# A change to a kernel

A Trainium2 kernel in raw Bass. Each change is traced through the code before it is run; then its result is given, and at the end why.

## The inputs

From the reference program:

~~~python
D_MODEL = 1024
BATCH = 1
SEQ = 512
DEPTH = 2
N_MIXERS = 2
N_POOL_GROUPS = 4
POOL_GROUP = D_MODEL // N_POOL_GROUPS
POOL_WINDOWS = (2, 4, 8, 16)
N_HEADS = 16
QK_NOPE = 64
QK_ROPE = 32
V_HEAD = 64
Q_LORA = D_MODEL // 4
KV_LORA = D_MODEL // 8
ROPE_THETA = 10000.0
D_FF = 11 * D_MODEL // 4
Q_BLOCK = 128
EPS = 1e-6
N_MOD = 9
N_POOL_LAYERS = (DEPTH + 1) // 2
N_MLA_LAYERS = DEPTH // 2
ATTN_SCALE = (QK_NOPE + QK_ROPE) ** -0.5
HEAD_DIM = 64
SB_HEADS = 8
SB_WIDTH = SB_HEADS * HEAD_DIM
NSA_HEADS = 8
NSA_KV_HEADS = 2
NSA_GROUP = NSA_HEADS // NSA_KV_HEADS
NSA_WIDTH = NSA_HEADS * HEAD_DIM
NSA_KV_WIDTH = NSA_KV_HEADS * HEAD_DIM
NSA_BRANCHES = 3
CMP_LEN = 32
CMP_STRIDE = 16
CMP_HIDDEN = 256
SEL_BLOCK = 64
SEL_TOP_N = 8
WINDOW = 512
NORM_EPS = 1e-6
FORCED_BONUS = 1e4
NEG_INF = -1e30
N_IN = 4 * SB_WIDTH + NSA_WIDTH + 6 * NSA_KV_WIDTH + NSA_BRANCHES * NSA_HEADS + NSA_WIDTH + 2 * D_MODEL
_drawn_inputs = setup_inputs
def setup_inputs(seed=0):
    out = dict(first_inputs(seed))
    for name, value in second_inputs(seed + 1).items():
        if name != "x":
            out[name + "_2"] = value
    return out
def setup_inputs(seed=0):
    import zlib
    import numpy as np
    out = dict(_drawn_inputs(seed))
    spreads = {}
    factors = {'pool_b': 3.956,
     'mla_q_norm': 6.183,
     'norm_g_2': 8.0,
     'q_norm_g_2': 8.0,
     'k_norm_g_2': 8.0,
     'cmp_pe_2': 8.0,
     'cmp_b1_2': 8.0}
    for name, (base, spread) in spreads.items():
        noise = np.random.default_rng([zlib.crc32(name.encode()), seed]).standard_normal(out[name].shape)
        drawn = base * np.exp(spread * noise) if base else spread * noise
        out[name] = __import__('jax').numpy.asarray(drawn.astype(out[name].dtype))
    for name, factor in factors.items():
        out[name] = (out[name] * factor).astype(out[name].dtype)
    return out
~~~

## The kernel

This version passes the check below. Parts that the changes do not touch are left out, as marked.

~~~python
from contextlib import ExitStack
import numpy as np
import concourse.bass as bass
from concourse import mybir
ALU = mybir.AluOpType
ACT = mybir.ActivationFunctionType
AXX = mybir.AxisListType.X
F32 = mybir.dt.float32
F32R = mybir.dt.float32r
I32 = mybir.dt.int32
P = 128
D = 1024
S = 512
# ... lines 14 to 30 left out
        self.sem, self.values, self.planned, self.given = sem, {}, 0, 0
# ... lines 32 to 39 left out
    def at(self, label):
        return self.values[label]
    def give(self, instruction, label):
        self.given += 1
        assert self.values[label] == self.given, (label, self.values[label], self.given)
        instruction.then_inc(self.sem, 1)
# ... lines 46 to 50 left out
        self.tile, self.sem, self.count, self.free = tile, sem, 0, None
# ... lines 52 to 54 left out
class Chain:
    def __init__(self, engine, sem):
        self.engine, self.sem, self.n = engine, sem, 0
    def link(self, instruction):
        instruction.then_inc(self.sem, 1)
        self.n += 1
    def sync(self):
        self.engine.wait_ge(self.sem, self.n)
# ... lines 63 to 67 left out
        self.at, self.n = {}, 0
    def add(self, name, n):
        self.at[name] = self.n
# ... lines 71 to 81 left out
def kernel_program(nc, stream, ada, xT, params, consts, constsr, pool_band, mla_rope, rope_cst,
                   pos, w2, held, out, NU):
    col = param_columns()
    with ExitStack() as ctx:
        top = [(nc.sbuf_base + 63) // 64 * 64]
        def at(name, shape, dt=F32):
            size = 4 * int(np.prod(shape[1:]))
            made = nc.alloc_sbuf_tensor_at(name, shape, dt, offset=top[0])
            top[0] += (size + 31) // 32 * 32
            return made
        x_base = top[0]
        X = at("X", [P, NC, S])
        keys_hi = nc.alloc_sbuf_tensor_at("keys_hi", [P, 2, 2, S], F32R, offset=x_base)
        keys_lo = nc.alloc_sbuf_tensor_at("keys_lo", [P, 2, 2, S], F32R, offset=x_base + 16 * S)
# ... lines 96 to 106 left out
        tb = at("tb", [P, 2, S])
# ... lines 108 to 178 left out
        psum = ctx.enter_context(nc.psum_tensor("psum", [P, 8, S], F32))
# ... lines 180 to 205 left out
        spread = Signal(sem("spread"))
# ... lines 207 to 209 left out
        scaled = Signal(sem("scaled"))
        part_hi = Signal(sem("part_hi"))
        h_ready = Signal(sem("h_ready"))
# ... lines 213 to 372 left out
        def low_gpsimd(pool, u):
            pool.wait_ge(hi_ready, u + 1)
            pool.tensor_tensor(w_lo[:, u % RING], source[u][0], w_hi[:, u % RING].bitcast(F32),
                               ALU.subtract).then_inc(lo_ready, 1)
# ... lines 377 to 385 left out
        def three_passes(pe, dst, weights, moving, first=True, last=True, skip=False):
            n, total = 0, 3 * len(weights)
            for wi, mi in ((0, 0), (1, 0), (0, 1)):
                for w, m in zip(weights, moving):
                    mm = pe.matmul(dst, w[wi], m[mi], start=(first and n == 0),
                                   stop=(last and n == total - 1), skip_group_check=skip)
                    n += 1
            return mm
# ... lines 394 to 401 left out
        def dense_first(pe, L, u, g, units, lag=4):
            for k in range(NC + lag):
                if k < NC:
                    pe.wait_ge(h_ready.sem, h_ready.at((L, k)))
# ... lines 406 to 446 left out
        def full_act(act, L, sources):
            for c, (src, wait) in enumerate(sources):
# ... lines 449 to 466 left out
        def pre_act(act, L, shift=None, between=None):
            for c in range(NC):
                act.wait_ge(scaled.sem, scaled.at((L, c)))
# ... lines 470 to 479 left out
        def scale_dve(dve, L, c, columns):
            if c >= 2:
                dve.wait_ge(h_ready.sem, h_ready.at((L, c - 2)))
# ... lines 483 to 500 left out
        def pre_dve(dve, L, columns, shift=None):
# ... lines 502 to 507 left out
        def post_chunk_act(act, L, n, g, y, scale=1.0 / 32, bias=0.0):
# ... lines 509 to 680 left out
        def ada_rows(dve, j, acc, ks):
            for k in ks:
# ... lines 683 to 685 left out
                src = ada_raw[:, k % 2]
# ... lines 687 to 1091 left out
        def pool_pe(pe, L):
            u, g = own[L, "u"], own[L, "g"]
            for group in range(4):
# ... lines 1095 to 1097 left out
                pe.wait_ge(h_ready.sem, h_ready.at((L, 2 * group + 1)))
# ... lines 1099 to 1110 left out
            pe.wait_ge(h_ready.sem, h_ready.at((L, "band")))
            for c in range(NC):
# ... lines 1113 to 1117 left out
                for t in range(4):
# ... lines 1119 to 1121 left out
                    for z in (z_hi, z_lo):
                        mm = pe.matmul(bank(g + c)[:, q0:q1], z[:, t, feat],
                                       band_hi[:, kind, c // 2, b0:b0 + q1 - q0],
                                       start=(t == 0 and z is z_hi), stop=(t == 3 and z is z_lo),
                                       skip_group_check=True)
# ... lines 1127 to 1133 left out
        def pool_act(act, L, before):
# ... lines 1135 to 1147 left out
            act.wait_ge(scaled.sem, scaled.at((L, "columns")))
# ... lines 1149 to 1180 left out
        def softmax_pe(pe, L, A, extra):
            last = 4 * A["tasks"]
# ... lines 1183 to 1218 left out
        def values_pe(pe, L, A, t, passes):
            g, first, final, dst = A["group"](t)
# ... lines 1221 to 1234 left out
        def softmax_act(act, L, A, extra):
            last = 4 * A["tasks"]
            def hi(k):
                t, i = divmod(k, 4)
                act.wait_ge(turned.sem, turned.at((L, k)))
# ... lines 1240 to 1247 left out
            for k in range(last):
# ... lines 1249 to 1251 left out
                if k >= 2:
                    act.wait_ge(turned.sem, turned.at((L, k - 2)))
# ... lines 1254 to 1262 left out
        def softmax_dve(dve, order, L, A, extra):
            last = 4 * A["tasks"]
# ... lines 1265 to 1306 left out
        turned = Signal(sem("turned"))
# ... lines 1308 to 1451 left out
        ROPE_ROWS = {0: (64, 64), 1: (32, 32), 2: (96, 64), 3: (0, 32)}
        def mla_extra(L):
# ... lines 1454 to 1473 left out
            def high(act, kind, p):
# ... lines 1475 to 1477 left out
                if kind == "q":
                    for t in (2 * p, 2 * p + 1):
                        src, to = ROPE_ROWS[t % 4]
                        for a, b in ((qt_hi, qr_hi), (qt_lo, qr_lo)):
                            act.dma_start(a[to:to + 32, t % 4].bitcast(F32), b[src:src + 32, t // 4].bitcast(F32)).then_inc(rope_moved[p % 2], 16)
# ... lines 1483 to 1540 left out
        def mla_pe(pe, L):
# ... lines 1542 to 1554 left out
            pe.wait_ge(h_ready.sem, h_ready.at((L, "cq", 1)))
# ... lines 1556 to 1562 left out
            for r in range(4):
                pe.wait_ge(evac.sem, evac.at(("g", g + r)))
                if r:
                    pe.wait_ge(scaled.sem, scaled.at((L, "rot", r - 2 if r >= 2 else "k")))
# ... lines 1567 to 1570 left out
            pe.wait_ge(h_ready.sem, h_ready.at((L, "rot", 3)))
# ... lines 1572 to 1583 left out
        def split_value_act(act, label, src, hi, factor=1.0):
            act.wait_ge(scaled.sem, scaled.at(label))
            part_hi.give(act.activation(hi, src, ACT.Copy, scale=factor), label)
        def split_value_dve(dve, label, src, hi, lo):
            dve.wait_ge(part_hi.sem, part_hi.at(label))
            h_ready.give(dve.tensor_tensor(lo, src, hi.bitcast(F32), ALU.subtract), label)
        def mla_act(act, order, L):
            u, g = own[L, "u"], own[L, "g"]
            def zeros(c):
                tile = (qt_hi, qt_lo, kt_hi, kt_lo)[c // 2]
                rows, first = ((slice(96, 128), 0), (slice(0, 32), 1))[c % 2]
                act.activation(tile[rows, first:4:2], ones[rows, 0:1].unsqueeze(2).broadcast_to((32, 2, S)), ACT.Copy, scale=0.0)
            pre_act(act, L, 12, between=zeros)
            for tile in (vt_hi, vt_lo):
                op = act.activation(tile[:, :, :, 1, :].rearrange("p a b n -> p (a b) n"),
                                    ones[:, 0:1].unsqueeze(2).broadcast_to((P, 8, 64)), ACT.Copy, scale=0.0)
# ... lines 1600 to 1610 left out
            for c in range(2):
                split_value_act(act, (L, "cq", c), ta[:, c], cq_hi[:, c])
            split_value_act(act, (L, "kv"), tb[:, 0], kv_hi[:])
            act.wait_ge(scaled.sem, scaled.at((L, "rot", "k")))
            for rows, first in ((slice(64, 96), 0), (slice(32, 64), 1)):
                op = act.activation(kt_hi[rows, first:4:2], tb[rows, 1:2].broadcast_to((32, 2, S)), ACT.Copy)
# ... lines 1617 to 1620 left out
            for r in range(4):
                split_value_act(act, (L, "rot", r), tb[:, r % 2], qr_hi[:, r])
# ... lines 1623 to 1633 left out
        def rotate_dve(dve, order, label, src, cos, sin, swapped, dst):
            order.step(dve.tensor_tensor(dst, src, cos, ALU.mult))
            dve.wait_ge(sums.sem, sums.at(label))
            order.step(dve.tensor_tensor(std[:, :dst.shape[1]], swapped, sin, ALU.mult))
            scaled.give(dve.tensor_tensor(dst, dst, std[:, :dst.shape[1]], ALU.add), label)
        def mla_dve(dve, order, L):
# ... lines 1640 to 1650 left out
            for c in range(2):
                scaled.give(dve.scalar_tensor_tensor(out=ta[:, c], in0=lat[:, c], scalar=par[:, qn + c:qn + c + 1],
                                                     in1=psum[:, 6], op0=ALU.mult, op1=ALU.mult), (L, "cq", c))
            dve.wait_ge(spread.sem, spread.at((L, "nkv")))
            scaled.give(dve.scalar_tensor_tensor(out=tb[:, 0], in0=lat[:, 2], scalar=par[:, kn:kn + 1],
                                                 in1=psum[:, 5], op0=ALU.mult, op1=ALU.mult), (L, "kv"))
            for c in range(2):
                split_value_dve(dve, (L, "cq", c), ta[:, c], cq_hi[:, c], cq_lo[:, c])
            split_value_dve(dve, (L, "kv"), tb[:, 0], kv_hi[:], kv_lo[:])
            dve.wait_ge(stage_loaded, own[L, "loaded"])
            rotate_dve(dve, order, (L, "rot", "k"), lat[:, 3], mrope[:, 0], mrope[:, 1], psum[:, 4], tb[:, 1])
            dve.wait_ge(part_hi.sem, part_hi.at((L, "rot", "k")))
            for rows, first in ((slice(64, 96), 0), (slice(32, 64), 1)):
                op = dve.tensor_tensor(kt_lo[rows, first:4:2], tb[rows, 1:2].broadcast_to((32, 2, S)),
                                       kt_hi[rows, first:4:2].bitcast(F32), ALU.subtract)
            h_ready.give(op, (L, "rot", "k"))
# ... lines 1667 to 1670 left out
            def by_cosine(r):
                dve.wait_ge(evac.sem, evac.at(("g", g + r)))
                dve.wait_ge(h_ready.sem, h_ready.at((L, "rot", r - 2 if r >= 2 else "k")))
                order.link(dve.tensor_tensor(tb[:, r % 2], rotary(r), mrope[:, 0], ALU.mult))
            def by_sine(r):
                dve.wait_ge(sums.sem, sums.at((L, "rot", r)))
                order.step(dve.tensor_tensor((std, rstd)[r % 2][:], psum[:, ROTARY_BANKS[r % 2]], mrope[:, 1],
                                             ALU.mult))
                scaled.give(dve.tensor_tensor(tb[:, r % 2], tb[:, r % 2], (std, rstd)[r % 2][:], ALU.add),
                            (L, "rot", r))
            for first in (0, 2):
# ... lines 1682 to 1685 left out
                for r in (first, first + 1):
                    split_value_dve(dve, (L, "rot", r), tb[:, r % 2], qr_hi[:, r], qr_lo[:, r])
# ... lines 1688 to 1732 left out
        nq_hi = at("nq_hi", [P, 4, S], F32R)
        q_lo_base = top[0]
        nq_lo = at("nq_lo", [P, 4, S], F32R)
        after_q = top[0]
        rotated_k = at("rotated_k", [P, 2, S])
        kc_hi = at("kc_hi", [P, 2, 32], F32R)
        kc_lo = at("kc_lo", [P, 2, 32], F32R)
# ... lines 1740 to 1753 left out
        vc_hi = at("vc_hi", [P, 3, 64], F32R)
        vc_lo = at("vc_lo", [P, 3, 64], F32R)
        rc = at("rc", [P, 6])
        halves = at("halves", [P, 24])
        pn_base = top[0]
        pn = at("pn", [P, 2, S])
        pt_base = top[0]
# ... lines 1761 to 1766 stand in the diff
        inv_hi = shared("inv_hi", std_base, [P, S], F32R)
        inv_lo = shared("inv_lo", rstd_base, [P, S], F32R)
        pick = shared("pick", zb_base + 4 * S, [P, 12 * 64], F32R)
        nf = at("nf", [P, 6, S])
        zk = at("zk", [P, 2, 2, S // 2])
        top[0] = pt_base
        pt1 = [[at("pt1_hi", [P, 13, P], F32R), at("pt1_lo", [P, 13, P], F32R)]]
# ... lines 1774 to 1824 left out
        def plan_hybrid(l):
# ... lines 1826 to 1858 left out
            for h in range(8):
                if h % 2 == 0:
                    prod.plan(("sb", L, h))
                else:
# ... lines 1863 to 1866 left out
                    h_ready.plan((L, "ya", h // 2))
# ... lines 1868 to 1917 left out
            scaled.plan((L, "vc"), (L, "angle", 0), (L, "angle", 1), (L, "f", 0), (L, "f", 1))
            part_hi.plan((L, "pick"), (L, "f", 0), (L, "f", 1), (L, "inv"))
            h_ready.plan((L, "f", 0), (L, "f", 1), (L, "inv"))
            for n in range(2):
                scaled.plan((L, "rot", n))
            scaled.plan((L, "gates"))
            for n in range(2, ITEMS):
                scaled.plan((L, "rot", n))
            scaled.plan((L, "xn", 6), (L, "rot", 6))
            for n in range(7):
                part_hi.plan((L, "rot", n))
                h_ready.plan((L, "rot", n))
# ... lines 1930 to 1932 left out
            def plan_values(t):
                if t % 6 == 5:
# ... lines 1935 to 1938 left out
                    h_ready.plan((L, "yb", t // 6))
# ... lines 1940 to 1971 left out
        def natural_pe(pe, u, g, per_unit, width, units_of, between=None):
            for m in range(units_of):
# ... lines 1974 to 1978 left out
                for t in range(4):
# ... lines 1980 to 1982 left out
                    mm = three_passes(
# ... lines 1984 to 1986 left out
                        first=(m == 0), last=(m == units_of - 1))
# ... lines 1988 to 1990 left out
        def sb_blocks(L, m):
            h, e = divmod(m, 2)
            if e == 0:
                return [(3, slice(3 * P, S), 4 + h % 2, 0), (2, slice(2 * P, S), 4 + h % 2, P)]
            g = own[L, "sbg", 0] + h // 2 + (2 if h % 2 else 0)
            return [(1, slice(P, S), 6 + h % 2, 0), (0, slice(0, S), g % 4, 0)]
        def sb_spans(L, m):
            blocks_of = sb_blocks(L, m)
            if m % 2 == 0:
                return [(psum[:, blocks_of[0][2], 0:3 * P], slice(0, 3 * P))]
            return [(psum[:, b, 0:S - j * P], slice(SB_AT[j], SB_AT[j] + S - j * P)) for j, _, b, _ in blocks_of]
        def sb_all(m):
            return slice(0, 3 * P) if m % 2 == 0 else slice(3 * P, SB_ALL)
        def sb_keys(pair):
            if pair < 2:
                return ka[:, pair, 0], ka[:, pair, 1]
            return keys_hi[:, :, pair % 2], keys_lo[:, :, pair % 2]
        def sb_pe(pe, L):
            def z(m):
# ... lines 2010 to 2017 left out
                for j, q, b, at_ in sb_blocks(L, m):
                    keys = slice(j * P, (j + 1) * P)
                    three_passes(pe, psum[:, b, at_:at_ + S - j * P],
                                 [(k_hi[:, h % 2, keys], k_lo[:, h % 2, keys])],
                                 [(ya_hi[:, h // 2, q], ya_lo[:, h // 2, q])],
                                 first=(at_ == 0), last=False, skip=True)
                    mm = pe.matmul(psum[:, b, at_:at_ + P], crr[:, R_IDENT], crr[:, R_STRICT_T], start=False,
                                   stop=True, skip_group_check=True)
                zs.give(mm, (L, m))
            def accumulate(m):
                pe.wait_ge(softplus.sem, softplus.at((L, m)))
                for j, q, b, at_ in sb_blocks(L, m):
                    for jj in range(j, 4):
                        dst = psum[:, b, at_ + (jj - j) * P:at_ + S - j * P]
                        for part in (sp_hi, sp_lo):
                            mm = pe.matmul(dst, crr[:, R_NEGTRI if jj == j else R_NEGONES],
                                           part[:, m // 2 % 2, SB_AT[jj]:SB_AT[jj] + S - jj * P],
                                           start=False, stop=True, skip_group_check=True)
                exponent.give(mm, (L, m))
            def values(h):
# ... lines 2038 to 2042 left out
                for wi, mi in ((0, 0), (1, 0), (0, 1)):
                    for j in range(4):
                        v = (va_hi, va_lo)[wi][:, j, h // 2, h % 2:h % 2 + 2, :].rearrange("p a n -> p (a n)")
                        span = slice(SB_AT[j], SB_AT[j] + S - j * P)
                        mm = pe.matmul(bank(g)[:, j * P:S], v, weights_low(h, span) if mi else wt_hi[h % 2][:, span],
                                       start=(n == 0 and h % 2 == 0), stop=(n == 11 and h % 2 == 1),
                                       skip_group_check=True)
# ... lines 2050 to 2059 left out
        def sb_act(act, order, L):
            def exps(m):
                if m < 16:
# ... lines 2063 to 2065 left out
                    for src, to in sb_spans(L, m):
                        order.link(act.activation(sb_t[:, to], src, ACT.Abs))
                    order.sync()
                    order.link(act.activation(sb_t[:, sb_all(m)], sb_t[:, sb_all(m)], ACT.Exp, scale=-1.0))
# ... lines 2070 to 2073 left out
            def weigh(m):
# ... lines 2075 to 2078 left out
                for n, (src, to) in enumerate(spans):
                    op = act.activation(sb_w[:, to], src, ACT.Exp)
                    if n + 1 < len(spans):
                        order.link(op)
# ... lines 2083 to 2097 left out
        def sb_out_act(act, L, p):
            act.wait_ge(evac.sem, evac.at(("g", own[L, "sbg", p])))
            part_hi.give(act.activation(ya_hi[:, p], rstd[:], ACT.Copy), (L, "ya", p))
        def sb_dve(dve, order, L):
            def softpluses(m):
# ... lines 2103 to 2105 left out
                for src, to in sb_spans(L, m):
                    order.link(dve.scalar_tensor_tensor(out=sb_t[:, to], in0=src, scalar=0.0,
# ... lines 2108 to 2111 left out
                softplus.give(dve.tensor_tensor(lo, t, hi.bitcast(F32), ALU.subtract), (L, m))
            def split_weights(m):
# ... lines 2114 to 2119 left out
                if m % 4 == 3:
                    spans = [slice(spans[0].start, WT_LAST), slice(WT_LAST, SB_ALL)]
                for n, span in enumerate(spans):
                    op = dve.tensor_tensor(weights_low(h, span), sb_w[:, span], wt_hi[h % 2][:, span].bitcast(F32),
                                           ALU.subtract)
                    if n + 1 < len(spans):
                        order.link(op)
                weights_lo.give(op, (L, m))
            def out(p, phase):
                g = own[L, "sbg", p]
                if phase == 0:
                    dve.wait_ge(prod.sem, prod.at(("g", g)))
                    if p:
                        dve.wait_ge(h_ready.sem, h_ready.at((L, "ya", p - 1)))
                    dve.wait_ge(value.sem, value.at((L, "za", p)))
                    evac.give(dve.tensor_tensor(rstd[:], bank(g), za[:, p], ALU.mult), ("g", g))
                else:
                    dve.wait_ge(part_hi.sem, part_hi.at((L, "ya", p)))
                    h_ready.give(dve.tensor_tensor(ya_lo[:, p], rstd[:], ya_hi[:, p].bitcast(F32),
                                                   ALU.subtract), (L, "ya", p))
# ... lines 2140 to 2150 left out
        def nsa_attention(l):
            L = ("hy", l)
            def parts(t):
                return t // 6, t % 6 // 3, t % 3
            def run(pe, t, i, dst):
                c, side, b = parts(t)
                if t == 2 and i == 0:
                    pe.wait_ge(h_ready.sem, h_ready.at((L, "rot", 6)))
                    pe.wait_ge(evac.sem, evac.at(("g", own[L, "gb"] + G_W[1])))
                q = slice(i * P, (i + 1) * P)
# ... lines 2161 to 2168 stand in the diff
                return pe.matmul(dst, crr[:, R_IDENT], crr[:, R_NEG31, 32 * i:32 * i + 32],
                                 start=False, stop=True, skip_group_check=True)
            def values(t, j):
                c, side, b = parts(t)
                pick = ((lambda v: v[:, j, b, side:side + 2, :]) if b < 2 else
                        (lambda v: v[:, side:side + 2, :]))
                pair = (nv_hi, nv_lo) if b < 2 else (vc_hi, vc_lo)
# ... lines 2176 to 2183 left out
            return {
# ... lines 2185 to 2187 left out
                "moving": lambda m, t, rows, j: pt1[t % 2][m][0:rows, 4 * j:3 * j + 4, :]
# ... lines 2189 to 2203 left out
        def merge_pe(pe, L, k):
            for x in range(MERGE_STEP * k, MERGE_STEP * (k + 1)):
# ... lines 2206 to 2213 left out
                moving = ((ya_hi, ya_lo) if kind == "a" else (h_hi, h_lo))[mi][:, c]
                mm = pe.matmul(merge_bank(f), weight, moving, start=(n == 0), stop=(n == 3 * per - 1),
                               skip_group_check=True)
# ... lines 2217 to 2220 left out
        def merge_act(act, L, k):
            for f in merge_ends(k - 1):
                kind, i, unit = MERGE[f]
                if kind == "a":
                    continue
                act.wait_ge(prod.sem, prod.at(("f", L, f)))
                if kind == "ga":
                    if i >= 2:
                        act.wait_ge(filled.sem, filled.at((L, MERGE.index(("a", i - 2, unit - i % 2 - 1)))))
                    dst = sq[:, i % 2]
                else:
                    dst = gate_b[:, i]
                gated.give(act.activation(dst, merge_bank(f), ACT.Tanh, scale=0.5), (L, f))
# ... lines 2234 to 2244 left out
        def nsa_extra(L):
            def run(eng, who, k, phase=0):
# ... lines 2247 to 2269 left out
                if who == "act":
                    eng.wait_ge(evac.sem, evac.at(("g", g)))
                    part_hi.give(eng.activation(nq_hi[:, c], rstd[:], ACT.Copy), (L, "yb", c))
                    return
                for s in steps:
                    if s == 0:
                        eng.wait_ge(prod.sem, prod.at(("g", g)))
                        if c:
                            eng.wait_ge(h_ready.sem, h_ready.at((L, "yb", c - 1)))
                        eng.wait_ge(value.sem, value.at((L, "zb", c)))
                        evac.give(eng.tensor_tensor(rstd[:], sparse_out(c), zb[:, c], ALU.mult), ("g", g))
                    else:
                        eng.wait_ge(part_hi.sem, part_hi.at((L, "yb", c)))
                        h_ready.give(eng.tensor_tensor(nq_lo[:, c], rstd[:], nq_hi[:, c].bitcast(F32),
# ... lines 2284 to 2292 stand in the diff
            c = col.at["k_norm_2"] + 3 * l + (1, 2, 0)[n - 4]
            return par[:, c:c + 1]
        def item_act(act, l, n):
            L, g = ("hy", l), own[("hy", l), "gb"] + B_Q + n
            act.wait_ge(prod.sem, prod.at(("g", g)))
            if n >= 2:
                act.wait_ge(sums.sem, sums.at((L, "rot", n - 2)))
            act.activation(sq[:, n % 2], bank(g), ACT.Square)
            sq_ready.give(act.activation(item(n)[0], bank(g), ACT.Copy, scale=item_gain(l, n)), (L, "n", n))
        def item_pe(pe, L, n):
            pe.wait_ge(sq_ready.sem, sq_ready.at((L, "n", n)))
            pe.matmul(psum[0:2 * ITEMS, 7], halves[:, 10 - 2 * n:22 - 2 * n], sq[:, n % 2], start=(n == 0),
                      stop=(n == ITEMS - 1), skip_group_check=True)
            if n >= 2:
                pe.wait_ge(turned_in.sem, turned_in.at((L, n - 2)))
            sums.give(pe.matmul(psum[:, 4 + n % 2], crf[:, 1], item(n)[0], start=True, stop=True), (L, "rot", n))
        def item_cosine_dve(dve, l, n):
            L, g = ("hy", l), own[("hy", l), "gb"] + B_Q + n
            dve.wait_ge(sq_ready.sem, sq_ready.at((L, "n", n)))
            evac.give(dve.scalar_tensor_tensor(out=item(n)[1], in0=bank(g), scalar=item_gain(l, n), in1=rcos[:, 0:S],
                                               op0=ALU.mult, op1=ALU.mult), ("g", g))
        def item_sine_dve(dve, order, L, n):
            dve.wait_ge(sums.sem, sums.at((L, "rot", n)))
            turned_in.give(dve.tensor_tensor(tb[:, n % 2], psum[:, 4 + n % 2], rsin[:, 0:S], ALU.mult), (L, n))
            dve.wait_ge(turned_in.sem, turned_in.at((L, n)))
            order.link(dve.tensor_tensor(item(n)[1], item(n)[1], tb[:, n % 2], ALU.add))
        def roots_act(act, L):
            act.wait_ge(sums.sem, sums.at((L, "rot", ITEMS - 1)))
            std_ready.give(act.activation(std[0:2 * ITEMS], psum[0:2 * ITEMS, 7], ACT.Sqrt, scale=1.0 / 64,
                                          bias=eps[0:2 * ITEMS, 0:1]), (L, "n"))
        def inverses_act(act, L):
            act.wait_ge(rstd_ready.sem, rstd_ready.at((L, "n")))
            part_hi.give(act.activation(inv_hi[0:2 * ITEMS], rstd[0:2 * ITEMS], ACT.Copy), (L, "inv"))
        def inverses_dve(dve, L):
            dve.wait_ge(std_ready.sem, std_ready.at((L, "n")))
            rstd_ready.give(dve.reciprocal(rstd[0:2 * ITEMS], std[0:2 * ITEMS]), (L, "n"))
            dve.wait_ge(part_hi.sem, part_hi.at((L, "inv")))
            h_ready.give(dve.tensor_tensor(inv_lo[0:2 * ITEMS], rstd[0:2 * ITEMS],
                                           inv_hi[0:2 * ITEMS].bitcast(F32), ALU.subtract), (L, "inv"))
        def item_spread_pe(pe, L, n):
            if n >= 2:
                pe.wait_ge(scaled.sem, scaled.at((L, "rot", n - 2)))
            rows = pick[0:2 * ITEMS, P * n:P * n + P]
            pe.matmul(psum[:, 6 + n % 2], rows, inv_hi[0:2 * ITEMS], start=True, stop=False)
# ... lines 2337 to 2361 stand in the diff
            for rows, side in SIDES:
                for tile in (keys_hi, keys_lo):
                    order.link(dve.memset(tile[rows, 1 - side].bitcast(F32), 0.0))
        KEY = {"x": slice(0, 32), "turned": slice(32, 64), "scratch": slice(64, 96)}
        def key_square_act(act, l):
            L = ("hy", l)
            act.wait_ge(evac.sem, evac.at(("g", own[L, "gb"] + G_W[0])))
            sq_ready.give(act.activation(sq[:, 0, 0:32], kcf[:], ACT.Square), (L, "n", 6))
# ... lines 2370 to 2376 left out
        def key_rotate_pe(pe, L):
            pe.wait_ge(scaled.sem, scaled.at((L, "xn", 6)))
            sums.give(pe.matmul(psum[:, 6, 0:32], crf[:, 1], tb[:, 1, KEY["x"]], start=True, stop=True), (L, "rot", 6))
        def key_norm_dve(dve, l):
# ... lines 2381 to 2384 left out
            scaled.give(dve.scalar_tensor_tensor(out=tb[:, 1, KEY["x"]], in0=kcf[:], scalar=item_gain(l, 6),
                                                 in1=rstd[:, 0:32], op0=ALU.mult, op1=ALU.mult), (L, "xn", 6))
        def key_rotate_dve(dve, order, L):
            dst, scratch = tb[:, 1, KEY["turned"]], tb[:, 1, KEY["scratch"]]
            dve.wait_ge(scaled.sem, scaled.at((L, "xn", 6)))
            order.step(dve.tensor_tensor(dst, tb[:, 1, KEY["x"]], rcos[:, S:S + 32], ALU.mult))
            dve.wait_ge(sums.sem, sums.at((L, "rot", 6)))
            order.step(dve.tensor_tensor(scratch, psum[:, 6, 0:32], rsin[:, S:S + 32], ALU.mult))
            scaled.give(dve.tensor_tensor(dst, dst, scratch, ALU.add), (L, "rot", 6))
        def key_hi_act(act, L):
            act.wait_ge(scaled.sem, scaled.at((L, "rot", 6)))
# ... lines 2396 to 2406 stand in the diff
            attention = nsa_attention(l)
            u, g = own[L, "ua"], own[L, "ga"]
            if l == 1:
                full_pe(pe, L)
                spread_pe(pe, (L, "pre"), 5, 5)
            dense_first(pe, L, u, g, 4)
            for c in range(4, 8):
                dense(pe, u + c, g + c)
# ... lines 2415 to 2429 left out
            def hidden(kv, m):
                to = g + G_H[kv]
                if m == 0:
                    pe.wait_ge(h_ready.sem, h_ready.at((L, "f", kv)))
# ... lines 2434 to 2439 left out
                mm = three_passes(pe, bank(to)[0:62, 0:256], fs, ws, first=(m == 0), last=(m == 3), skip=True)
                prod.give(mm, ("u", v))
            def transposed(kv):
# ... lines 2443 to 2445 left out
                for half in range(2):
                    mm = pe.transpose(bank(to)[:, 62 * half:62 * half + 62],
                                      tb[0:62, 0, P * half:P * half + P], ident[0:62, 0:62])
# ... lines 2449 to 2465 left out
            pe.wait_ge(h_ready.sem, h_ready.at((L, "inv")))
# ... lines 2467 to 2490 left out
            pe.wait_ge(h_ready.sem, h_ready.at((L, "rot", ITEMS - 1)))
            softmax_pe(pe, L, attention, nsa_extra(L))
            u, g = own[L, "uc"], own[L, "gc"]
            pe.wait_ge(h_ready.sem, h_ready.at((L, "yb", 3)))
            pe.wait_ge(gated.sem, gated.at((L, len(MERGE) - 1)))
            for n in range(NC):
                pe.wait_ge(lo_ready, u + n // 2 + 1)
                free_bank(pe, g + n)
                mm = three_passes(pe, bank(g + n), unit_blocks(u + n // 2, range(4 * (n % 2), 4 * (n % 2) + 4)),
                                  chunks_of(nq_hi, nq_lo, range(4)))
# ... lines 2501 to 2504 left out
            for k in range(NC):
                pe.wait_ge(h_ready.sem, h_ready.at((L, "mg", k)))
                mm = three_passes(pe, bank(g), unit_blocks(u, [k]), [(mg_hi[:, k], mg_lo(k))],
                                  first=(k == 0), last=(k == NC - 1))
            prod.give(mm, ("u", u))
            free_bank(pe, g + 1)
            for n in range(1, NC):
                pe.wait_ge(lo_ready, u + n + 1)
                mm = three_passes(pe, bank(g + n), unit_blocks(u + n, range(NC)),
# ... lines 2514 to 2517 left out
        def hybrid_act(act, order, l, before):
# ... lines 2519 to 2532 left out
            if l == 0:
                act.wait_ge(stage_loaded, own[L, "loaded0"])
                part_hi.give(act.activation(crr[:], cload[:], ACT.Copy), "crr")
            for c in range(8):
                split_hi(act, u + c + RING)
                if c < 4:
                    evac_split_act(act, g + c, ya_hi[:, c], 0.125)
                    continue
# ... lines 2541 to 2543 left out
                for rows, side in SIDES:
                    op = act.activation(sb_keys(c - 4)[0][rows, side], bank(g + c)[rows], ACT.Copy)
# ... lines 2546 to 2548 left out
            for t in range(4):
                act.wait_ge(prod.sem, prod.at(("g", g + 8 + t)))
                evac_hi.give(act.activation(
                    va_hi[:, t, :, 0:3:2, :], bank(g + 8 + t).rearrange("p (a b n) -> p a b n", a=4, b=2),
                    ACT.Copy), g + 8 + t)
# ... lines 2554 to 2564 left out
            def trig(k):
                act.wait_ge(scaled.sem, scaled.at((L, "angle", k)))
                value.give(act.activation((rsin, rcos)[k][:], flat((tb, sq)[k], TAB), ACT.Sin), (L, "trig", k))
# ... lines 2568 to 2576 left out
            def high(p):
# ... lines 2578 to 2624 left out
            high(19)
            high(20)
            hidden_silu(0)
            high(21)
            high(22)
            gate_hidden(2)
            high(23)
            key_square_act(act, l)
            high(24)
# ... lines 2634 to 2638 left out
            act.wait_ge(scaled.sem, scaled.at((L, "vc")))
            evac_hi.give(act.activation(vc_hi[0:NCMP, 0:3:2, :],
                                        bank(g + G_W[1])[0:NCMP, 0:P].rearrange("p (a n) -> p a n", a=2),
                                        ACT.Copy), g + G_W[1])
# ... lines 2643 to 2645 left out
            for n in range(NC):
                if n % 2 == 0:
                    split_hi(act, u + n // 2 + LEAD)
                split_value_act(act, (L, "mg", n), sq[:, n % 2], mg_hi[:, n], 0.5)
# ... lines 2650 to 2653 left out
        def tables_dve(dve, order, L):
# ... lines 2655 to 2658 left out
            order.link(dve.tensor_scalar(a[:, S + 31:S + 32], t[:, 31:32], 1.0 / 32, None, ALU.mult))
# ... lines 2660 to 2667 left out
            for k in range(2):
                r = flat((tb, sq)[k], TAB)
                order.step(dve.tensor_scalar(t, a, 1 / two_pi, 0.25 * k, ALU.mult, ALU.add))
                order.step(dve.tensor_scalar(t, t, magic, None, ALU.add))
                order.step(dve.tensor_scalar(t, t, magic, None, ALU.subtract))
# ... lines 2673 to 2677 left out
                scaled.give(dve.tensor_scalar(r, r, 3.1415925, -3.1415925, ALU.min, ALU.max), (L, "angle", k))
            dve.wait_ge(value.sem, value.at((L, "trig", 1)))
            order.step(dve.tensor_scalar(rsin[:], rsin[:], rc[:, 1:2], None, ALU.mult))
        def hybrid_dve(dve, order, l):
# ... lines 2682 to 2688 left out
            order.link(dve.memset(va_hi[:, :, :, 1, :].bitcast(F32), 0.0))
            order.step(dve.memset(va_lo[:, :, :, 1, :].bitcast(F32), 0.0))
            for c in range(8):
                split_lo(dve, u + c + LEAD)
                if c < 4:
# ... lines 2694 to 2696 left out
                    order.link(dve.memset(ka[rows, :, 1 - c // 2, 1 - side].bitcast(F32), 0.0))
                    evac_split_dve(dve, g + c, ya_hi[:, c], ya_lo[:, c], 0.125)
                    continue
# ... lines 2700 to 2703 left out
                for rows, side in SIDES:
                    op = dve.tensor_tensor(lo[rows, side], bank(g + c)[rows], hi[rows, side].bitcast(F32), ALU.subtract)
# ... lines 2706 to 2709 left out
            for t in range(4):
                dve.wait_ge(evac_hi.sem, evac_hi.at(g + 8 + t))
                evac.give(dve.tensor_tensor(
                    va_lo[:, t, :, 0:3:2, :], bank(g + 8 + t).rearrange("p (a b n) -> p a b n", a=4, b=2),
                    va_hi[:, t, :, 0:3:2, :].bitcast(F32), ALU.subtract), ("g", g + 8 + t))
# ... lines 2715 to 2720 left out
            order.link(dve.memset(nv_hi[:, :, :, 1, :].bitcast(F32), 0.0))
            order.link(dve.memset(nv_lo[:, :, :, 1, :].bitcast(F32), 0.0))
            order.link(dve.memset(kcf[:], 0.0))
            order.link(dve.memset(vc_lo[:].bitcast(F32), 0.0))
            order.link(dve.memset(kc_hi[:].bitcast(F32), 0.0))
            order.link(dve.memset(kc_lo[:].bitcast(F32), 0.0))
            scaled.give(dve.memset(vc_hi[:].bitcast(F32), 0.0), (L, "vc"))
            order.step(dve.memset(halves[:], 0.0))
            order.link(dve.memset(halves[0:64, 10:11], 1.0))
            order.link(dve.memset(halves[64:128, 11:12], 1.0))
            c = col.at["q_norm_2"] + l
            order.link(dve.tensor_scalar(qgain[:], par[:, c:c + 1], 0.125, None, ALU.mult))
            order.sync()
            tables_dve(dve, order, L)
            for kv in range(2):
                dve.wait_ge(prod.sem, prod.at(("g", g + kv)))
                for side in range(2):
                    for odd in range(2):
                        op = dve.tensor_copy(zk[64 * odd:64 * odd + 64, kv, side],
                                             bank(g + kv)[64 * side:64 * side + 64, odd:S:2])
                        if side + odd < 2:
                            order.link(op)
                evac.give(op, ("g", g + kv))
            for kv in range(2):
                pe_col = col.at["cmp_pe"] + 32 * l + 16 * kv
                dve.wait_ge(evac.sem, evac.at(("g", g + kv)))
                for side in range(2):
                    for a in range(2):
                        blocks_of = zk[:, kv, side].rearrange("p (j b) -> p b j", b=8)[:, :, a:a + 31]
                        dst = f_sum[kv][:].rearrange("p (q s j) -> p q s j", q=16, s=2)[:, 8 * a:8 * a + 8, side]
                        op = dve.tensor_tensor(dst, blocks_of,
                                               par[:, pe_col + 8 * a:pe_col + 8 * a + 8].unsqueeze(2).broadcast_to((P, 8, 31)),
                                               ALU.add)
                        if side == 1 and a == 1:
                            scaled.give(op, (L, "f", kv))
                        else:
                            order.link(op)
            for kv in range(2):
                split_value_dve(dve, (L, "f", kv), f_sum[kv][:], (f_hi, f1_hi)[kv][:], (f_lo, f1_lo)[kv][:])
# ... lines 2760 to 2766 left out
            for t in range(4):
                dve.wait_ge(evac_hi.sem, evac_hi.at(g + G_N + t))
                order.link(dve.tensor_tensor(
                    nv_lo[:, t, :, 0:3:2, :],
                    bank(g + G_N + t)[:, 0:256].rearrange("p (a b n) -> p a b n", a=2, b=2),
                    nv_hi[:, t, :, 0:3:2, :].bitcast(F32), ALU.subtract))
# ... lines 2773 to 2781 left out
            def hidden_out(kv):
                dve.wait_ge(prod.sem, prod.at(("g", g + G_H[kv])))
                evac.give(dve.tensor_copy(tb[0:62, 0, 0:256], bank(g + G_H[kv])[0:62, 0:256]), ("g", g + G_H[kv]))
# ... lines 2785 to 2789 left out
            for t in range(4):
                op = dve.tensor_scalar(gt[:, t, 0:8], gt[:, t, 0:8], rc[:, 2 + t:3 + t], None, ALU.mult)
                if t < 3:
                    order.link(op)
                else:
                    scaled.give(op, (L, "gates"))
            gate_hidden(0)
# ... lines 2797 to 2802 stand in the diff
            dve.wait_ge(prod.sem, prod.at(("g", g + G_W[0])))
            evac.give(dve.tensor_copy(kcf[:, 0:NCMP], bank(g + G_W[0])[:, 0:NCMP]), ("g", g + G_W[0]))
            hidden_out(1)
            hidden_turned(1)
# ... lines 2807 to 2813 stand in the diff
                vc_hi[0:NCMP, 0:3:2, :].bitcast(F32), ALU.subtract), ("g", g + G_W[1]))
            dve.wait_ge(scaled.sem, scaled.at((L, "gates")))
            softmax_dve(dve, order, L, attention, nsa_extra(L))
            g = own[L, "gc"]
            def merge_lo(n):
                dve.wait_ge(part_hi.sem, part_hi.at((L, "mg", n)))
                h_ready.give(dve.scalar_tensor_tensor(out=mg_lo(n), in0=sq[:, n % 2], scalar=0.5,
                                                      in1=mg_hi[:, n].bitcast(F32), op0=ALU.mult,
                                                      op1=ALU.subtract), (L, "mg", n))
            for n in range(NC):
                dve.wait_ge(prod.sem, prod.at(("g", g + n)))
                if n >= 2:
                    dve.wait_ge(h_ready.sem, h_ready.at((L, "mg", n - 2)))
# ... lines 2827 to 2832 left out
                scaled.give(dve.tensor_tensor(m, m, merged_a(n), ALU.add), (L, "mg", n))
# ... lines 2834 to 2849 left out
        last = ("hy", 1)
# ... lines 2851 to 2856 left out
        def _(sp):
# ... lines 2858 to 2873 left out
            for c in range(NC):
                sp.wait_ge(*stream_ready(last, c))
# ... lines 2876 to 2956 left out
def hybrid_units(units, blocks, w_in, cmp_w1, w_up_a, w_up_b, w_out):
# ... lines 2958 to 2969 left out
    def by_rows(m, per):
# ... lines 2971 to 2973 left out
        for k in range(0, NC, per):
            part = b[k:k + per].transpose(1, 0, 2).reshape(P, -1)
            made.append(np.concatenate([part, np.zeros((P, UNIT - part.shape[1]), f)], 1))
# ... lines 2977 to 3091 left out
~~~

## The check

Each version is built for the chip and then run in the instruction-level simulator with its race detector on. The run must end, and the outputs must be finite and agree with the reference within bounds. A version can fail by a data race, a semaphore race, a deadlock, NaN or inf, wrong values, a read of memory that it has not written, or a refusal by the build. The simulator fills memory that was never written with NaN and refuses most reads of bytes that still belong to an earlier tile.

## Change 1, to the kernel above

~~~diff
--- before.py
+++ after.py
@@ -1761,6 +1761,7 @@
         def shared(name, tile, shape, dt=F32):
             return nc.alloc_sbuf_tensor_at(name, shape, dt, offset=tile)
         rotated_q = shared("rotated_q", q_lo_base, [P, 4, S])
+        nq_first, nq_second = nq_hi, nq_lo
         f_sum = [shared("f_sum0", f_lo_base, [P, 992]), shared("f_sum1", pn_base, [P, 992])]
         f1_hi = shared("f1_hi", ta_base, [P, 992], F32R)
         f1_lo = shared("f1_lo", pn_base, [P, 992], F32R)
@@ -2161,8 +2162,9 @@
                 w = (i + 1) * P if b < 2 else 32
                 moving = ((keys_hi[:, side, b, 0:w], keys_lo[:, side, b, 0:w]) if b < 2 else
                           (kc_hi[:, side], kc_lo[:, side]))
-                three_passes(pe, dst, [(nq_hi[:, c, q], nq_lo[:, c, q])], [moving], last=False,
-                             skip=True)
+                both_halves = (nq_first, nq_second)[side][:, c, q]
+                for part in range(2):
+                    pe.matmul(dst, both_halves, moving[part], start=(part == 0), stop=False, skip_group_check=True)
                 if b < 2:
                     return pe.matmul(dst[:, i * P:(i + 1) * P], crr[:, R_IDENT], crr[:, R_CAUSAL],
                                      start=False, stop=True, skip_group_check=True)
@@ -2284,9 +2286,9 @@
                                                        ALU.subtract), (L, "yb", c))
             return run
         def item(n):
-            if n < 4:
-                return nf[:, n], rotated_q[:, n], nq_hi[:, n], nq_lo[:, n]
-            return nf[:, n], rotated_k[:, n - 4], None, None
+            return nf[:, n], rotated_q[:, n] if n < 4 else rotated_k[:, n - 4]
+        def item_scaled(n):
+            return tb[:, n % 2] if n < 4 else rotated_k[:, n - 4]
         def item_gain(l, n):
             if n < 4:
                 return qgain[:]
@@ -2337,25 +2339,33 @@
             spread.give(pe.matmul(psum[:, 6 + n % 2], rows, inv_lo[0:2 * ITEMS], start=False, stop=True),
                         (L, "n", n))
         def item_scale_dve(dve, order, L, n):
+            if n in (2, 3):
+                dve.wait_ge(h_ready.sem, h_ready.at((L, "rot", n - 2)))
+                order.sync()
             dve.wait_ge(spread.sem, spread.at((L, "n", n)))
-            scaled.give(dve.tensor_tensor(item(n)[1], item(n)[1], psum[:, 6 + n % 2], ALU.mult), (L, "rot", n))
+            scaled.give(dve.tensor_tensor(item_scaled(n), item(n)[1], psum[:, 6 + n % 2], ALU.mult), (L, "rot", n))
         SIDES = ((slice(0, 64), 0), (slice(64, 128), 1))
+        OTHER = (slice(64, 128), slice(0, 64))
         def item_hi_act(act, L, n):
-            if n < 4:
-                split_value_act(act, (L, "rot", n), item(n)[1], item(n)[2])
-                return
             act.wait_ge(scaled.sem, scaled.at((L, "rot", n)))
             for rows, side in SIDES:
-                op = act.activation(keys_hi[rows, side, n - 4], rotated_k[rows, n - 4], ACT.Copy)
+                dst = (nq_first, nq_second)[side][rows, n] if n < 4 else keys_hi[rows, side, n - 4]
+                op = act.activation(dst, item_scaled(n)[rows], ACT.Copy)
             part_hi.give(op, (L, "rot", n))
         def item_lo_dve(dve, order, L, n):
-            if n < 4:
-                split_value_dve(dve, (L, "rot", n), item(n)[1], item(n)[2], item(n)[3])
-                return
             dve.wait_ge(part_hi.sem, part_hi.at((L, "rot", n)))
             for rows, side in SIDES:
-                op = dve.tensor_tensor(keys_lo[rows, side, n - 4], rotated_k[rows, n - 4],
-                                       keys_hi[rows, side, n - 4].bitcast(F32), ALU.subtract)
+                src = item_scaled(n)[rows]
+                if n < 4:
+                    tile = (nq_first, nq_second)[side]
+                    op = dve.tensor_tensor(tile[OTHER[side], n], src, tile[rows, n].bitcast(F32), ALU.subtract)
+                    if side == 0:
+                        order.link(op)
+                    continue
+                high = keys_hi[rows, side, n - 4].bitcast(F32)
+                order.link(dve.tensor_copy(keys_hi[OTHER[side], side, n - 4], high))
+                order.link(dve.tensor_tensor(keys_lo[rows, side, n - 4], src, high, ALU.subtract))
+                op = dve.tensor_tensor(keys_lo[OTHER[side], side, n - 4], src, high, ALU.subtract)
             h_ready.give(op, (L, "rot", n))
         def key_zeros_dve(dve, order, l):
             dve.wait_ge(x_held, 16 * (l + 1))
@@ -2396,11 +2406,13 @@
             for rows, side in SIDES:
                 op = act.activation(kc_hi[rows, side], tb[rows, 1, KEY["turned"]], ACT.Copy)
             part_hi.give(op, (L, "rot", 6))
-        def key_lo_dve(dve, L):
+        def key_lo_dve(dve, order, L):
             dve.wait_ge(part_hi.sem, part_hi.at((L, "rot", 6)))
             for rows, side in SIDES:
-                op = dve.tensor_tensor(kc_lo[rows, side], tb[rows, 1, KEY["turned"]], kc_hi[rows, side].bitcast(F32),
-                                       ALU.subtract)
+                src, high = tb[rows, 1, KEY["turned"]], kc_hi[rows, side].bitcast(F32)
+                order.link(dve.tensor_copy(kc_hi[OTHER[side], side], high))
+                order.link(dve.tensor_tensor(kc_lo[rows, side], src, high, ALU.subtract))
+                op = dve.tensor_tensor(kc_lo[OTHER[side], side], src, high, ALU.subtract)
             h_ready.give(op, (L, "rot", 6))
         def hybrid_pe(pe, l):
             L = ("hy", l)
@@ -2797,6 +2809,8 @@
             scale_pair(2)
             scale_pair(4)
             gate_hidden(1)
+            dve.wait_ge(h_ready.sem, h_ready.at((L, "rot", 3)))
+            order.sync()
             hidden_out(0)
             hidden_turned(0)
             gate_hidden(2)
@@ -2807,7 +2821,7 @@
             key_norm_dve(dve, l)
             gate_hidden(3)
             key_rotate_dve(dve, order, L)
-            key_lo_dve(dve, L)
+            key_lo_dve(dve, order, L)
             dve.wait_ge(evac_hi.sem, evac_hi.at(g + G_W[1]))
             evac.give(dve.tensor_tensor(
                 vc_lo[0:NCMP, 0:3:2, :], bank(g + G_W[1])[0:NCMP, 0:P].rearrange("p (a n) -> p a n", a=2),
~~~

### Trace

1. The diff, hunk by hunk.
 - Names: `nq_first, nq_second = nq_hi, nq_lo`, with no new bytes. `rotated_q` stays on `q_lo_base`, so it aliases `nq_second`.
 - `run`: three passes become two matmuls per score tile. The stationary is `(nq_first, nq_second)[side][:, c, q]`; the moving operands are the high and low keys.
 - `item`, `item_scaled`: scaled queries go to `tb[:, n % 2]`, scaled keys stay in `rotated_k`.
 - `item_scale_dve`: waits on h_ready for n = 2 and 3, plus `order.sync()`.
 - `item_hi_act`, `item_lo_dve`: per-side writes, with low query halves and key copies going to the other 64 partitions.
 - `key_lo_dve`: the same for `kc_hi`, `kc_lo`, with an `order` argument added at definition and call.
 - `hybrid_dve`: a wait on `("rot", 3)` and a sync before `hidden_out(0)`.

2. Is the algebra of `run` right? For side 0, `nq_first[0:64, c]` gets the rounded query from ACT. `nq_first[64:128, c]` gets `src[0:64] - tile[0:64]`, the low part, since `OTHER[0]` is `slice(64, 128)`. `keys_hi[0:64, 0, b]` is high K and `keys_hi[64:128, 0, b]` its copy; `keys_lo` carries low K in both halves. Part 0 yields (qh+ql)·kh and part 1 yields (qh+ql)·kl, which includes the old three products and one small extra. For side 1, `nq_second[64:128]` is high and `[0:64]` is low, while `keys_hi[0:64, 1, b]` is the copy. The sum is the same with the roles exchanged, and all 128 rows of both operands carry values.

3. Accumulation flags. Part 0 has `start=True`, part 1 `start=False`, and the causal or `R_NEG31` matmul still follows with `stop=True`. `dst` is the one the three passes used. The first flag clears the bank's bits exactly once per tile, as the previous first pass did. Widths are (i+1)·128, from 128 to 512, or 32; none exceeds a bank.

4. Does ACT destroy `rotated_q` while it is needed? Item n: scale reads `rotated_q[:, n]` and writes `tb[:, n % 2]`, giving scaled ("rot", n). ACT runs `act.wait_ge(scaled.sem, scaled.at((L, "rot", n)))` before writing `nq_second[64:128, n]`. DVE overwrites `[0:64, n]` only after part_hi. Other columns n are untouched, so `rotated_q[:, 3]` survives items 0 to 2. Each column is consumed before it is replaced.

5. The two slots of `tb`. Item 0 uses slot 0, item 1 slot 1, item 2 slot 0 again. Readers of slot 0 for item 0 are two ACT copies and two DVE subtractions. The DVE subtraction waits on part_hi, which ACT gives on its second copy; scale 2 then waits for h_ready ("rot", 0) and runs `order.sync()` for the linked side-0 subtraction. Both readers have finished. Item 3 against item 1 is the same.

6. Could the h_ready wait in scale 2 block the queue that must give it? The giver is `item_lo_dve(0)` on the same DVE. The printed calls are `scale_pair(2)`, `scale_pair(4)`, with the gates between pair 0 and pair 2 in the scaled plan. The body of `scale_pair` is left out. If a pair does its two scales and then its two lows, h_ready ("rot", 0) and ("rot", 1) are issued before scale 2. The printed lines give no sign of a lag; this remains an unverified placement. The wait on ("rot", 3) before `hidden_out(0)` follows both later pairs.

7. Who held `tb` before scale 0 and 1? `item_sine_dve` wrote slots through n = 5, and the adds read them. Add 4 is followed by sine 5 and a wait on `turned_in` 5. `inverses_dve` waits for part_hi ("inv"), itself after the DVE reciprocal. With the adds issued ahead of the reciprocal, add 5 is finished too; that placement is in left-out lines. PE reads `rotated` data through `item(n)[0]`, which is `nf`, not `tb`. ACT's Sin reads of `tb` precede the wait on `("trig", 1)`.

8. Who uses `tb` afterwards? `hidden_out(0)` writes `tb[0:62, 0, 0:256]`; item 2's readers are done because h_ready ("rot", 3) is later on the same counter and ACT's copies came before it. `key_norm_dve` writes `tb[:, 1, 0:32]` later still, after item 3. The added wait and sync cover exactly these. The body of `gate_hidden` is left out.

9. Zero memsets against the new key copies. `key_zeros_dve` clears `keys_hi[rows, 1 - side]`, the very halves now copied into. If it ran after the copies, scores would lose the low-query term. The stick-breaking keys for pairs 2 and 3 live in the same tiles (`sb_keys`) and need those zeros, so the clearing belongs before that attention; its call is not printed. Between it and item 4 stand scaled by DVE, ACT, and part_hi back to DVE, so the write order holds. Layer 1 clears again under `x_held`, 32.

10. Do stick-breaking PE reads of `keys_hi` race with the new copies? ACT already overwrites `keys_hi[rows, side, n - 4]` in the same slots, so its order behind PE is needed regardless. DVE's copy waits on part_hi after ACT, for the same slot index n - 4, and inherits that order. `keys_lo` follows it too.

11. Consumer waits. PE waits for h_ready ("rot", 5) before `softmax_pe`; h_ready sits on the last DVE write, behind the linked copies on the strict-FIFO Vector queue. The original also hung h_ready on the last of two writes. For the compressed keys, t = 2, i = 0 waits for ("rot", 6), given after all of `key_lo_dve`. `kc_hi` memsets come before `order.sync()` far earlier. Column 31 of `kcf` is zero, so it is defined.

12. Operand legality. Each subtraction has both SBUF inputs starting at the same partition, 0 or 64, so the cross-quadrant hang that the Trainium skill describes in "VectorE: DVE Perf Modes" does not arise. Outputs start at 64 or 0, as `zk[64 * odd...]` copies already shift halves. Copies into `keys_hi` write F32R from already rounded values. ACT writes full F32R slices of 64 rows. Shapes are [64, 512], and [64, 32] for `kc`.

13. Output reuse: `nq_hi[:, c]` and `nq_lo[:, c]` receive the gated result after prod of chunk c. The score matmuls for chunk c, t = 6c to 6c+5, precede that prod; chunk c+1 lives in other columns. The new reads touch only column c, so reuse stays ordered.

14. Semaphore counts. part_hi and h_ready are still given once per item in the same order; the extra ops that increment a semaphore use `order.link`, which counts itself in `n`. `key_lo_dve` has its single printed call updated. `item(n)[2]` and `[3]` have no printed user left.

15. Weighing: no certain fault appears. The riskiest access is scale 2 writing `tb[:, 0]`, closed by the h_ready ("rot", 0) wait with `order.sync()`. The residue is the unseen body of `scale_pair` and other unseen users of `tb`. The forecast is that the version will pass.

Verdict before the run: it passes the check (chance of passing: 83 in 100).

### Result

The version passed the check.

## Why change 1 passed

A near version failed with a data race:

~~~text
RaceCondition: Single-core race (core 0)
WRITE(tb_59) without proper synchronization with prior op READ(tb_59) which is DVE instruction #1998, but this WRITE is only synchronized with DVE instructions through #1997.
Prior Instruction I-30492 : DVE TensorTensor wait:S[part_hi]>=76 out=[dt.float32r@nq_hi_140_set+131072:[[2048, 64], [1, 512]]] in=[dt.float32@tb_59_set:[[1024, 64], [1, 512]], dt.float32@nq_hi_140_set:[[2048, 64], [1, 512]]] op=AluOpType.subtract 
[cut]
~~~

From that version to this one:

~~~diff
--- before.py
+++ after.py
@@ -2340,4 +2340,7 @@
                         (L, "n", n))
         def item_scale_dve(dve, order, L, n):
+            if n in (2, 3):
+                dve.wait_ge(h_ready.sem, h_ready.at((L, "rot", n - 2)))
+                order.sync()
             dve.wait_ge(spread.sem, spread.at((L, "n", n)))
             scaled.give(dve.tensor_tensor(item_scaled(n), item(n)[1], psum[:, 6 + n % 2], ALU.mult), (L, "rot", n))
@@ -2357,4 +2360,6 @@
                     tile = (nq_first, nq_second)[side]
                     op = dve.tensor_tensor(tile[OTHER[side], n], src, tile[rows, n].bitcast(F32), ALU.subtract)
+                    if side == 0:
+                        order.link(op)
                     continue
                 high = keys_hi[rows, side, n - 4].bitcast(F32)
@@ -2805,4 +2810,6 @@
             scale_pair(4)
             gate_hidden(1)
+            dve.wait_ge(h_ready.sem, h_ready.at((L, "rot", 3)))
+            order.sync()
             hidden_out(0)
             hidden_turned(0)
~~~

The change sends the scaled queries through `tb[:, n % 2]`, so item 2 overwrites the slot that item 0 filled. Item 0 still has two readers on each of ACT and DVE, and that slot is the easiest place to break.

The near version's message names a DVE subtract whose output is partition 64 of `nq_hi` (131072 = 64 × 2048) in column 0. That is side 0 of item 0, reading slot 0 of `tb`. The later WRITE was ordered only through #1997, one instruction short of the reader #1998. The message cuts off the WRITE's identity; likely it is `item_scale_dve` for n = 2, the next printed writer of that slot.

The passing version orders it. `dve.wait_ge(h_ready.sem, h_ready.at((L, "rot", n - 2)))` covers the side-1 subtract and with it the side-0 one issued before it on the same engine; `order.link(op)` with `order.sync()` covers the side-0 one as well. ACT's copies are covered because both subtracts wait on part_hi, given by ACT's second copy. The wait on `("rot", 3)` and the sync before `hidden_out(0)` do the same for later writers of `tb`.

The rule, from the message, is that a write by a DVE instruction needs synchronization with an earlier DVE instruction's read of the same bytes, even though both run on the same engine. The algebra also holds: the stationary tile stacks high and low query halves against duplicated keys.

The trace in hindsight. The forecast was right. Step 5 decided it, and step 15 named the same access and closing lines. Step 8 covers the later reuse by `hidden_out(0)`. Steps 6, 7 and 9 rest partly on left-out lines: the body of `scale_pair`, the order of the last rotation adds before the first scales, and the call of `key_zeros_dve`. Step 8 also leaves the body of `gate_hidden` unread. The pass shows no deadlock, race or wrong value from these in the simulator. What a chip would do with the near version's unordered overwrite is not run.

To carry over. When a change routes values through a two-slot scratch tile, check that the write for item n waits for every reader of item n - 2, including same-engine readers, and that a reader whose completion no semaphore counted is covered by a waited increment on a later compute instruction of its engine, or is linked before the sync.
